# A change to a kernel

A Trainium2 kernel in Tile for eight cores. Each change is traced through the code before it is run; then its result is given, and at the end why.

## The inputs

From the reference program:

~~~python
D_MODEL = 2048
BATCH = 1
SEQ = 256
DEPTH = 2
GRID_W = 64
HEAD_DIM = 128
N_HEADS = 16
N_KV = 4
GROUP = N_HEADS // N_KV
Q_WIDTH = N_HEADS * HEAD_DIM
KV_WIDTH = N_KV * HEAD_DIM
AXIS_DIM = HEAD_DIM // 2
ROPE_THETA = 10000.0
Q_BLOCK = 128
N_FOURIER_GROUPS = 4
FOURIER_GROUP_DIM = 256
F_WIDTH = N_FOURIER_GROUPS * FOURIER_GROUP_DIM
IN_WIDTH = Q_WIDTH + 2 * KV_WIDTH + F_WIDTH
N_BRANCHES = 2
MEM_TOKENS = 256
X_HEADS = 4
X_HEAD_DIM = 128
X_WIDTH = X_HEADS * X_HEAD_DIM
D_FF = 5632
CONV_WIDTH = 3
EPS = 1e-6
kernel_name = "hybrid_gqa_fourier_memxattn_convffn_encoder"
_drawn_inputs = setup_float32
def setup_float32(seed: int = 0) -> dict:
    key = jax.random.key(0)
    ks = jax.random.split(key, 24)
    L = DEPTH
    def dense(k, shape, fan_in):
        return jax.random.normal(k, shape, jnp.float32) * (fan_in ** -0.5)
    def gain(k, shape):
        return 1.0 + 0.02 * jax.random.normal(k, shape, jnp.float32)
    return {
        'x': jax.random.normal(ks[0], (BATCH, SEQ, D_MODEL), jnp.float32),
        'mem': jax.random.normal(ks[1], (BATCH, MEM_TOKENS, D_MODEL), jnp.float32),
        'mix_pre_g': gain(ks[2], (L, D_MODEL)),
        'w_in': dense(ks[3], (L, D_MODEL, IN_WIDTH), D_MODEL),
        'q_norm_g': gain(ks[4], (L, HEAD_DIM)),
        'k_norm_g': gain(ks[5], (L, HEAD_DIM)),
        'w_attn_o': dense(ks[6], (L, Q_WIDTH, D_MODEL), Q_WIDTH),
        'w_four_o': dense(ks[7], (L, F_WIDTH, D_MODEL), F_WIDTH),
        'w_gate': dense(ks[8], (L, D_MODEL, N_BRANCHES * D_MODEL), D_MODEL),
        'b_gate': 0.01 * jax.random.normal(ks[9], (L, N_BRANCHES * D_MODEL), jnp.float32),
        'w_mix_o': dense(ks[10], (L, D_MODEL, D_MODEL), D_MODEL),
        'mix_post_g': gain(ks[11], (L, D_MODEL)),
        'xa_pre_g': gain(ks[12], (L, D_MODEL)),
        'mem_norm_g': gain(ks[13], (L, D_MODEL)),
        'w_xq': dense(ks[14], (L, D_MODEL, X_WIDTH), D_MODEL),
        'w_xkv': dense(ks[15], (L, D_MODEL, 2 * X_WIDTH), D_MODEL),
        'w_xo': dense(ks[16], (L, X_WIDTH, D_MODEL), X_WIDTH),
        'xa_post_g': gain(ks[17], (L, D_MODEL)),
        'ffn_pre_g': gain(ks[18], (L, D_MODEL)),
        'w_up': dense(ks[19], (L, D_MODEL, 2 * D_FF), D_MODEL),
        'conv_w': dense(ks[20], (L, CONV_WIDTH, 2 * D_FF), CONV_WIDTH),
        'conv_b': 0.01 * jax.random.normal(ks[21], (L, 2 * D_FF), jnp.float32),
        'w_down': dense(ks[22], (L, D_FF, D_MODEL), D_FF),
        'ffn_post_g': gain(ks[23], (L, D_MODEL)),
    }
def setup_float32(seed=0):
    import zlib
    import numpy as np
    out = dict(_drawn_inputs(seed))
    spreads = {}
    factors = {'q_norm_g': 8.0,
     'k_norm_g': 8.0,
     'b_gate': 8.0,
     'mix_post_g': 2.939,
     'xa_pre_g': 3.614,
     'xa_post_g': 3.38,
     'ffn_pre_g': 2.933,
     'conv_b': 6.088,
     'ffn_post_g': 4.243}
    for name, (base, spread) in spreads.items():
        noise = np.random.default_rng([zlib.crc32(name.encode()), seed]).standard_normal(out[name].shape)
        drawn = base * np.exp(spread * noise) if base else spread * noise
        out[name] = __import__('jax').numpy.asarray(drawn.astype(out[name].dtype))
    for name, factor in factors.items():
        out[name] = (out[name] * factor).astype(out[name].dtype)
    return out
def setup_inputs():
    return {k: jnp.asarray(v).astype(jnp.bfloat16) for k, v in setup_float32(0).items()}
~~~

## The kernel

This version passes the check below. Parts that the changes do not touch are left out, as marked.

~~~python
import numpy as np
import ml_dtypes
import concourse.bass as bass
from concourse import mybir
from concourse.replica_groups import get_cc_xor_peer_info
BF = mybir.dt.bfloat16
FP = mybir.dt.float16
F32 = mybir.dt.float32
ACT = mybir.ActivationFunctionType
ALU = mybir.AluOpType
AX = mybir.AxisListType
G8 = [list(range(8))]
D = 2048
L = 2
EPS = 1e-6
NW = 7
def input_shard_spec():
    A = ("core_a", "core_b", "hbm")
    return {
        "x": (None, A, None),
        "mem": (None, A, None),
        "w_attn_o": (None, None, A),
        "w_four_o": (None, None, A),
        "w_mix_o": (None, A, None),
        "w_xkv": (None, None, A),
        "w_down": (None, A, None),
    }
def _bf(a):
    return np.ascontiguousarray(np.asarray(a, np.float32).astype(ml_dtypes.bfloat16))
def _fp(a):
    return np.ascontiguousarray(np.asarray(a, np.float32).astype(np.float16))
def _consts():
    ident = np.eye(128)
    sel = np.zeros((128, 2, 32))
    for r in range(8):
        for p in range(16):
            for b in range(2):
                sel[r * 16 + p, b, b * 16 + p] = 1.0
    sel4 = np.zeros((128, 32))
    pat = np.zeros((128, 128))
    for i in range(128):
        sel4[i, i % 32] = 1.0
        pat[i, i // 8 * 8:i // 8 * 8 + 8] = 1.0 / D
    seq = 256
    rows = np.repeat(np.arange(seq // 64), 64).astype(np.float64)
    cols = np.tile(np.arange(64), seq // 64).astype(np.float64)
    inv = 1.0 / (10000.0 ** (np.arange(0, 64, 2) / 64.0))
    ang = np.stack([rows[:, None] * inv, cols[:, None] * inv], axis=1)
    c, s = np.cos(ang), np.sin(ang)
    ct = np.concatenate([c, c], axis=-1).reshape(seq, 128)
    st = np.concatenate([-s, s], axis=-1).reshape(seq, 128)
    rope = np.stack([ct, st], 1).reshape(2, 128, 2, 128).transpose(1, 0, 2, 3)
    n = np.arange(256)
    th = 2 * np.pi * ((n[:, None] * n[None, :]) % 256) / 256
    C, S = np.cos(th) / 16, np.sin(th) / 16
    cs = np.concatenate([C, S], 1).reshape(2, 128, 512).transpose(1, 0, 2)
    dh = np.stack([np.stack([C[:, h * 128:h * 128 + 128], -S[:, h * 128:h * 128 + 128]], 1) for h in range(2)])
    dh = dh.reshape(2, 2, 128, 2, 128).transpose(0, 2, 1, 3, 4)
    dh[1] = dh[1][:, ::-1].copy()
    E = np.zeros((128, 2, 128))
    for q in range(4):
        for h in range(2):
            E[48 + 4 * (L - 1) + q, h, 2 * q + h::8] = 1.0
    wide = np.zeros((128, 136))
    for i in range(128):
        wide[i, 8 * (i % 16) + 7] = 1.0
    fb = np.concatenate([pat, rope.reshape(128, 512)], 1)
    hb = np.concatenate([ident, sel4, sel.reshape(128, 64), sel.reshape(128, 64) * 0.5, E.reshape(128, 256), wide,
                         cs.reshape(128, 1024), dh[0].reshape(128, 512), dh[1].reshape(128, 512)], 1)
    return np.ascontiguousarray(fb.astype(np.float32)), _fp(hb)
def kernel(tc, ins, outs):
    nc = tc.nc
    KF, KH = _consts()
    pid = nc.sync.partition_id()
    hp = pid // 2
    with (
        tc.sbuf_pool(name="cst", bufs=1) as cst,
        tc.sbuf_pool(name="wts", bufs=NW) as wts,
        tc.sbuf_pool(name="act", bufs=1) as sb,
        tc.sbuf_pool(name="act2", bufs=2) as sb2,
        tc.psum_pool(name="ps", bufs=3) as pp,
        tc.psum_pool(name="pd", bufs=5) as pdp,
        tc.manual_schedule(engines={mybir.EngineType.PE, mybir.EngineType.SP}),
    ):
        def psum(shape, dt=F32):
            return pp.tile(shape, dt, name="ps", tag="ps")
        def psum_d(shape):
            return pdp.tile(shape, F32, name="pd", tag="pd")
        zz = cst.tile([128, 128], BF, name="zz")
        nc.vector.memset(zz[:], 0.0)
        def warm(n):
            pw = psum_d([128, 512])
            for _ in range(n):
                nc.tensor.matmul(pw[:].rearrange("p (a c) -> p a c", a=4), zz[:], zz[:].unsqueeze(1).to_broadcast([128, 4, 128]), start=True, stop=True)
        LNEXP, GELU = 6, 11
        tab = {"set": None, "load": None, "ops": []}
        def after(i, j, cls=mybir.DependencyClass.NoSync):
            tc.add_manual_dep(i.ins, j.ins.name, mybir.DependencyInfo(cls, mybir.DependencyReason.DATA), reason="order")
        def act(out, in_, func, **kw):
            need = LNEXP if func in (ACT.Ln, ACT.Exp) else GELU
            if need != tab["set"]:
                ld = nc.scalar.add_instruction(mybir.InstLoadActFuncSet(
                    name=nc.get_next_instruction_name(), engine=mybir.EngineType.Activation, act_func_set_id=need))
                for o in tab["ops"]:
                    after(ld, o)
                tab.update(set=need, load=ld, ops=[])
            i = nc.scalar.activation(out, in_, func, **kw)
            after(i, tab["load"])
            tab["ops"].append(i)
            return i
        def evict(i, out, in_):
            if i % 2 == 0:
                return nc.vector.tensor_copy(out, in_)
            return nc.scalar.copy(out, in_)
        xs = cst.tile([128, 512], BF, name="xs")
        ms = cst.tile([128, 512], BF, name="ms")
        fb = cst.tile([128, 640], F32, name="fb")
        hb = cst.tile([128, 1704 + 512], FP, name="hb")
        grow = cst.tile([56, 512], BF, name="grow")
        qgr = cst.tile([1, 512], BF, name="qgr")
        bgr = cst.tile([4, 256], BF, name="bgr")
        cwr = cst.tile([16, 704], BF, name="cwr")
        dfb, dhb = nc.inline_tensor(KF, "k_fb"), nc.inline_tensor(KH, "k_hb")
        nc.vector.memset(grow[:], 0.0)
        def grow_load(eng, i):
            n_ = ("mix_pre_g", "xa_pre_g", "ffn_pre_g", "mem_norm_g", "mix_post_g", "xa_post_g", "ffn_post_g")[i]
            eng(grow[8 * i:8 * i + 8, :], ins[n_].rearrange("l (q c) -> (l q) c", q=4))
        nc.sync.dma_start(out=xs[:], in_=ins["x"][0].flatten().rearrange("(p c) -> p c", p=128))
        grow0 = cst.tile([8, 512], BF, name="grow0")
        nc.scalar.dma_start(out=hb[:, 0:288], in_=dhb[:, 0:288])
        nc.scalar.dma_start(out=grow0[:], in_=ins["mix_pre_g"].rearrange("l (q c) -> (l q) c", q=4))
        nc.scalar.dma_start(out=qgr[:, 0:256], in_=ins["q_norm_g"].rearrange("l d -> (l d)").unsqueeze(0))
        nc.scalar.dma_start(out=qgr[:, 256:512], in_=ins["k_norm_g"].rearrange("l d -> (l d)").unsqueeze(0))
        epst = cst.tile([128, 1], F32, name="epst")
        nc.vector.memset(epst[:], EPS)
        ones_h = cst.tile([1, 128], FP, name="ones_h")
        nc.vector.memset(ones_h[:], 1.0)
        mean1 = cst.tile([128, 128], BF, name="mean1")
        nc.vector.memset(mean1[:], 1.0 / D)
        sel4s = cst.tile([128, 32], F32, name="sel4s")
        pat = fb[:, 0:128]
        rope = fb[:, 128:640].rearrange("p (b s d) -> p b s d", b=2, s=2)
        identh, sel4 = hb[:, 0:128], hb[:, 128:160]
        sel, selh = (hb[:, o:o + 64].rearrange("p (b c) -> p b c", b=2) for o in (160, 224))
        Em = hb[:, 288:544].rearrange("p (n c) -> p n c", n=2)
        wide = hb[:, 544:680]
        cs = hb[:, 680:1704].rearrange("p (b c) -> p b c", b=2)
        dh = hb[:, 1704:2216].rearrange("p (c s d) -> p c s d", c=2, s=2)
        stream = []
        def wdma(out, in_, gate=None):
            i = nc.sync.dma_start(out=out, in_=in_)
            if len(stream) >= 7:
                after(i, stream[-4], mybir.DependencyClass.Sync)
            if gate is not None:
                after(i, gate, mybir.DependencyClass.Sync)
            stream.append(i)
        def wtile():
            return wts.tile([128, 4096], BF, name="w", tag="w")
        def cols_into(t, o, src, c0, w, gate, bs=range(4)):
            for b in bs:
                wdma(t[:, b::4, o:o + w], src[:, bass.ds(c0, w)].rearrange("(q p b) c -> b p q c", q=4, p=128)[b], gate)
        def rows_load(src, nk, w, gate=None):
            t = wtile()[:, 0:nk * w].rearrange("p (k c) -> p k c", k=nk)
            n = 1024 // w if w < 1024 else 0
            if n:
                for i in range(0, nk, n):
                    wdma(t[:, i:i + n, :], src[128 * i:128 * (i + n), :].rearrange("(k p) c -> p k c", p=128), gate)
            else:
                for i in range(nk):
                    r = min(128, src.shape[0] - 128 * i)
                    if r < 128:
                        for c in range(0, w, 1024):
                            wdma(t[r:128, i, c:c + 1024], src[128 * i - 128 + r:128 * i, c:c + 1024], gate)
                    for c in range(0, w, 1024):
                        wdma(t[0:r, i, c:c + 1024], src[128 * i:128 * i + r, c:c + 1024], gate)
            return t
        W = {}
        def load(l, name, gate=None, bs=range(4)):
            if name == "qkv":
                t = sb.tile([128, 16, 384], BF, name="wqkv") if bs[0] == 0 else W[l, name]
                for b in bs:
                    for o, c0, w in ((0, pid * 256, 256), (256, hp * 128 + pid % 2 * 512 + 2048, 128)):
                        cols_into(t, o, ins["w_in"][l], c0, w, gate, [b])
            elif name == "u":
                t = wtile()[:, 0:2048].rearrange("p (k c) -> p k c", k=16)
                cols_into(t, 0, ins["w_in"][l], pid * 128 + 3072, 128, gate)
            elif name in ("gf", "ga"):
                src, c0 = {"gf": ("w_gate", pid * 256 + 2048), "ga": ("w_gate", pid * 256)}[name]
                t = wtile().rearrange("p (k c) -> p k c", k=16)
                cols_into(t, 0, ins[src][l], c0, 256, gate)
            elif name == "fo":
                t = rows_load(ins["w_four_o"][l], 8, 256, gate)
            elif name == "ao":
                t = rows_load(ins["w_attn_o"][l], 16, 256, gate)
            elif name == "mx":
                t = rows_load(ins["w_mix_o"][l], 2, 2048, gate)
            elif name == "xkv":
                t = xkv
                for z in (l,):
                    for q in range(0, 4, 2):
                        for b in range(2):
                            wdma(t[:, z, 4 * (q + b):4 * (q + b) + 4, :],
                                 ins["w_xkv"][z][512 * (q + b):512 * (q + b) + 512, :].rearrange("(p b) c -> p b c", p=128), gate)
            elif name[:2] == "xq":
                hh = int(name[2])
                t = wtile().rearrange("p (k c) -> p k c", k=8)
                for q in range(2):
                    r0 = 512 * (2 * hh + q)
                    for b in range(0, 4, 2):
                        wdma(t[:, 4 * q + b:4 * q + b + 2, :], ins["w_xq"][l][r0:r0 + 512, :].rearrange("(p b) c -> p b c", p=128)[:, b:b + 2, :], gate)
            elif name[:2] == "xo":
                hh = int(name[2])
                t = rows_load(ins["w_xo"][l][256 * hh:256 * hh + 256, :], 2, 2048, gate)
            elif name[:2] == "up":
                i = int(name[2])
                c0 = pid * 704 + 5632 * (i % 2)
                if i < 2:
                    t = wtile().rearrange("p (k c) -> p k c", k=16)
                    cols_into(t, 0, ins["w_up"][l], c0, 256, gate)
                else:
                    t = wtile()[:, 0:8 * 448].rearrange("p (k c) -> p k c", k=8)
                    q0 = i // 2 * 2 - 2
                    for b in range(4):
                        wdma(t[:, b::4, :], ins["w_up"][l][:, bass.ds(c0 + 256, 448)].rearrange("(q p b) c -> b p q c", q=4, p=128)[b][:, q0:q0 + 2, :], gate)
            else:
                i = int(name[2])
                t = rows_load(ins["w_down"][l][256 * i:min(704, 256 * i + 256), :], 2, 2048, gate)
            W[l, name] = t
        def loads(l, names, gate=None):
            for n in names.split():
                if l < L:
                    load(l, n, gate)
        gT_ = cst.tile([128, 4, 56], F32, name="gT_")
        gT0 = cst.tile([128, 4, 8], F32, name="gT0")
        def gains_T(rows, n, out):
            pg = psum([128, 4, n])
            for b in range(4):
                nc.tensor.matmul(pg[:, b, :], rows[:, b::4], identh[0:n, 0:n], start=True, stop=True)
            nc.vector.tensor_copy(out[:], pg[:])
        def gt(n, l):
            return gT0[:, :, 4 * l:4 * l + 4] if n == 0 else gT_[:, :, 8 * n + 4 * l:8 * n + 4 * l + 4]
        qg = cst.tile([128, 2, L, 128], F32, name="qg")
        bgt = cst.tile([128, 2, 4], F32, name="bgt")
        cw = cst.tile([128, 6, 16], F32, name="cw")
        cw5 = cst.tile([128, 8], F32, name="cw5")
        def late_loads():
            ld = nc.sync.dma_start
            ld(fb[:, 128:640], dfb[:, 128:640])
            ld(ms[:], ins["mem"][0].flatten().rearrange("(p c) -> p c", p=128))
            for i in range(1, 7):
                grow_load(ld, i)
            ld(hb[:, 680:1704], dhb[:, 680:1704])
            ld(bgr[:], ins["b_gate"].rearrange("l (z c) -> (l z) c", z=2)[:, bass.ds(pid * 256, 256)])
            ld(dh, dhb[:, bass.ds(pid % 2 * 512 + 1704, 512)].rearrange("p (c s d) -> p c s d", c=2, s=2))
            ld(cwr[0:12, :], ins["conv_w"].rearrange("l t (g c) -> (l t g) c", g=2)[:, bass.ds(pid * 704, 704)])
            ld(cwr[12:16, :], ins["conv_b"].rearrange("l (g c) -> (l g) c", g=2)[:, bass.ds(pid * 704, 704)])
        def last_loads():
            nc.sync.dma_start(out=fb[:, 0:128], in_=dfb[:, 0:128])
            nc.sync.dma_start(out=hb[:, 288:680], in_=dhb[:, 288:680])
        def qk_gains():
            pq = psum([128, 512])
            nc.tensor.matmul(pq[:], ones_h[:], qgr[:], start=True, stop=True)
            nc.scalar.copy(qg[:].rearrange("p z l d -> p (z l d)"), pq[:])
        def rope_tab(l):
            rt = sb.tile([128, 2, 2, 2, 128], F32, name="rt")
            rk = sb.tile([128, 2, 2, 128], F32, name="rk")
            for g in range(2):
                c, s_ = (rt[:, :, i, 0, :] if g == 0 else rk[:, i] for i in range(2))
                nc.gpsimd.tensor_tensor(c, rope[:, :, 0, :], qg[:, g, l, :].unsqueeze(1).to_broadcast([128, 2, 128]), op=ALU.mult)
                g_ = qg[:, g, l, :].rearrange("p (a h i) -> p a h i", a=2, h=2)
                for hf in range(2):
                    for tb in range(2):
                        o, r = (t.rearrange("p (a h i) -> p a h i", a=2, h=2) for t in (s_[:, tb], rope[:, tb, 1, :]))
                        nc.gpsimd.tensor_tensor(o[:, :, hf, :], r[:, :, hf, :], g_[:, :, 1 - hf, :], op=ALU.mult)
            for tb in range(2):
                nc.gpsimd.tensor_copy(rt[:, tb, :, 1, :], rt[:, tb, :, 0, :])
            return rt, rk
        def small_params():
            pb = psum([128, 2, 4])
            for j in range(2):
                nc.tensor.matmul(pb[:, j, :], bgr[:, 128 * j:128 * j + 128], identh[0:4, 0:4], start=True, stop=True)
            nc.vector.tensor_scalar(bgt[:], pb[:], 0.5, None, op0=ALU.mult)
            pc = psum([128, 6, 16])
            for i in range(5):
                nc.tensor.matmul(pc[:, i, :], cwr[:, 128 * i:128 * i + 128], identh[0:16, 0:16], start=True, stop=True)
            for o in range(2):
                nc.tensor.matmul(pc[64 * o:64 * o + 64, 5, :], cwr[:, 640:704], identh[0:16, 0:16], start=True, stop=True, tile_position=(0, 64 * o))
            nc.vector.tensor_copy(cw[:], pc[:])
            for o in range(2):
                nc.vector.tensor_copy(cw5[64 * o:64 * o + 64, :], cw[64 * o:64 * o + 64, 5, o:16:2])
        def post_gain_row():
            pg = psum([128, 256])
            for h in range(2):
                nc.tensor.matmul(pg[:], Em[32:56, h, :], grow[32:56, 256 * h:256 * h + 256], start=h == 0, stop=h == 1)
            t = sb.tile([128, 256], BF, name="gb2", tag="U")
            nc.scalar.copy(t[:], pg[:])
            return t
        gg = cst.tile([128, 4, 4 * L], F32, name="gg")
        def gain_products():
            nc.vector.tensor_tensor(gg[:], gT_[:, :, 32:40], gT_[:, :, 8:16], op=ALU.mult)
        def bt(r, n):
            return r.unsqueeze(1).to_broadcast([128, n, 32])
        def norm_T(xv, gt, split=False, order=None):
            pb = [psum([128, 2, 128]) for _ in range(2)]
            pt = [t[:].rearrange("p b (t q) -> p b q t", q=4) for t in pb]
            S = psum([128, 32])
            y2 = [sb2.tile([128, 2, 4, 32], BF, name="y2n") for _ in range(2)]
            t = sb2.tile([128, 4, 4, 32], F32, name="tT", tag="t")
# ... lines 309 to 320 left out
            rn = sb2.tile([128, 32], F32, name="rn")
# ... lines 322 to 324 left out
            for b in range(4):
                h = sb2.tile([128, 4, 32], FP, name=f"hT{b}")
# ... lines 327 to 332 left out
            xT = sb2.tile([128, 4, 4, 32], F32, name="xT")
            for c in range(2):
                nc.scalar.copy(xT[:, :, 2 * c:2 * c + 2], pt[c].rearrange("p b q t -> p q b t"))
            w3 = sb2.tile([128, 3, 32], F32, name="w3")
            nc.scalar.copy(w3[:, 2, :], S[:])
            nc.vector.tensor_tensor(t[:].rearrange("p b q t -> p (b q) t"), t[:].rearrange("p b q t -> p (b q) t"), bt(rn[:], 16), op=ALU.mult)
            for b in range(4):
                h = sb2.tile([128, 4, 32], FP, name=f"hT{b}")
# ... lines 341 to 345 left out
        def gather(sets):
            es, vs = [], []
            for hs, name, pool in sets:
                es.append([pool.tile([128, 8, 4, 32], FP, name=f"h_{name}{b}", tag=f"{name}{b}") for b in range(4)])
                vs += [e[:].rearrange("p r q t -> p r (q t)") for e in es[-1]]
            hs = [h for z in sets for h in z[0]]
            with tc.collective(replica_groups=G8, shared_outs=vs, sems=len(vs)) as cc:
                incs = [cc.remote_dma_broadcast_einops(v, h[:].rearrange("p q t -> p (q t)"), remote_sem=cc.sems[n], repeat="R p f -> S p R f")
                        for n, (v, h) in enumerate(zip(vs, hs))]
                for n, v in enumerate(vs):
                    cc.wait_inc(cc.sems[n], incs[n], acquire=[v])
            return es
        def sumsq(ys):
            ss = sb2.tile([128, 2], F32, name="ss")
            for i, y in enumerate(ys):
                sq = sb.tile([128, 256], BF, name="sq")
                nc.scalar.activation(sq[:], y, ACT.Square, accum_out=ss[:, i:i + 1])
            return [ss[:, 0:1], ss[:, 1:2]]
        def residual_last(y, gb, xc):
            ss = sb2.tile([128, 1], F32, name="ss")
            sq = sb.tile([128, 256], BF, name="sq")
            nc.scalar.activation(sq[:], y, ACT.Square, accum_out=ss[:])
            z = sb2.tile([128, 256], F32, name="zl", tag="t")
# ... lines 369 to 372 left out
            r = sb2.tile([128, 1], F32, name="rs")
            act(r[:], pm[:], ACT.Ln, bias=epst[:])
            act(r[:], r[:], ACT.Exp, scale=-0.5)
            xo = sb2.tile([128, 256], BF, name="xo")
            nc.vector.scalar_tensor_tensor(xo[:], z[:], r[:], xc[:], op0=ALU.mult, op1=ALU.add)
            yield xo
        def straight(xT):
            xh = sb.tile([128, 4, 4, 32], FP, name="xh", tag="qkT")
# ... lines 381 to 385 left out
            xc = sb.tile([128, 512], F32, name="xc", tag="qk")
            nc.scalar.copy(xc[:], px[:])
            xb = [sb.tile([128, 256], F32, name=f"xb{b}", tag=("qkT", "xg")[b]) for b in range(2)]
# ... lines 389 to 394 left out
        def bq(g, q):
            return g[:, :, q].unsqueeze(2).to_broadcast([128, 4, 32])
        def pre_scale(eng, xT, g, dt):
            xg = sb.tile([128, 4, 4, 32], dt, name="xg", tag="xg")
            for q in range(4):
                eng.tensor_tensor(xg[:, q], xT[:, q], bq(g, q), op=ALU.mult)
            return xg
        def stats_T(steps, emit, gb, xT, w3, gbg=None, on_zg=None, on_ln=None, on_red=None):
            pyT = [psum_d([128, 2, 4, 32]), psum([128, 2, 4, 32])]
            S1, S2 = psum([128, 32]), psum([128, 2, 32])
            z = sb2.tile([128, 4, 4, 32], F32, name="z", tag="t")
            y2 = [sb.tile([128, 4, 32], BF, name=f"y2{q}") for q in range(4)]
            p2 = [sb.tile([128, 4, 2, 32], BF, name=f"p2{q}") for q in range(4)]
            ysb = [sb.tile([128, 4, 32], F32, name=f"ysb{q}") for q in range(4)]
            zg = [sb.tile([128, 4, 32], FP, name=f"zg{q}") for q in range(4)] if on_zg is not None else None
# ... lines 410 to 429 left out
            ln = sb2.tile([128, 32], F32, name="ln")
            rr = sb2.tile([128, 2, 32], F32, name="rr")
# ... lines 432 to 436 left out
            w3n = sb2.tile([128, 3, 32], F32, name="w3")
            mul = nc.vector.tensor_tensor(w3[:, 0:2], S2[:], rr[:], op=ALU.mult)
            red = nc.vector.tensor_reduce(w3n[:, 2, :], w3[:].rearrange("p k t -> p t k"), axis=AX.X, op=ALU.add)
            rn = sb2.tile([128, 32], F32, name="rn")
# ... lines 441 to 445 left out
        def next_x(eng, z, rr, xT):
            xn = sb2.tile([128, 4, 4, 32], F32, name="xT")
            o = xn[:].rearrange("p q b t -> p (q b) t")
            eng.tensor_tensor(o, z[:].rearrange("p q b t -> p (q b) t"), bt(rr[:, 0], 16), op=ALU.mult)
            eng.tensor_tensor(xn[:], xn[:], xT[:], op=ALU.add)
            return xn
        def next_h(z, rr, xT, g, rn, order):
            mul, red = order
            xn = sb2.tile([128, 4, 4, 32], F32, name="xT")
            v = sb2.tile([128, 4, 4, 32], F32, name="v", tag="t2")
            hs, last = [], None
            for c in ((0, 1), (2,), (3,)):
# ... lines 458 to 465 left out
                for b in c:
                    h = sb2.tile([128, 4, 32], FP, name=f"hT{b}")
# ... lines 468 to 470 left out
        def reduce_scatter(head, nh, tail, mid=None):
            rc = [sb.tile([128, 2, 512], FP, name=f"rc{q}", tag=f"rc{q}") for q in range(4)]
            ys = [sb.tile([128, 2, 512], FP, name=f"ys{q}", tag=f"ys{q}") for q in range(4)]
# ... lines 474 to 480 left out
                for p in parts:
                    ps_ = pre.get(p)
                    if ps_ is None:
                        ps_ = psum_d([128, 512])
                        head(ps_, *p)
                    tail(ps_, *p)
                    q, b = p
                    evict(b, ys[q][:, b, :], ps_[:])
                    if b == 1:
                        incs.append(cc.remote_dma_broadcast_einops(rc[q][:], ys[q][:], remote_sem=cc.sems[q], rearrange="R (S p) b f -> S (R p) b f"))
                for q in range(4):
                    cc.wait_inc(cc.sems[q], incs[q], acquire=[rc[q][:]])
                if mid is not None:
                    mid()
            return rc
        def sum_T(rc, selm):
            def emit(q, out):
                for b in range(4):
                    for tb in range(2):
                        mm = nc.tensor.matmul(out[:, b, 16 * tb:16 * tb + 16], rc[q][:, tb, b::4], selm[:, 0, 0:16], start=True, stop=True)
                        if q == 2 and b + tb == 0:
                            got[0] = mm
            return emit
        def finish_layers(head, nh, tail, gb, xb):
            rc = [sb.tile([128, 2, 512], FP, name=f"rl{g}", tag=f"rc{g}") for g in range(4)]
            ys = [sb.tile([128, 2, 512], FP, name=f"yl{g}", tag=f"ys{g}") for g in range(4)]
            rv, yv = ([t[:] for t in z[:3]] + [z[3][:, i:i + 1] for i in range(2)] for z in (rc, ys))
            eo = [sb.tile([128, 8, 256], BF, name=f"eo{b}", tag=f"eh{b}") for b in range(2)]
            parts = [(q, b) for b in range(2) for q in range(4)]
            outp = [(0, 0, 128), (1, 0, 64), (1, 64, 128)]
            dest = [eo[b][i:j] for b, i, j in outp]
            with tc.collective(replica_groups=G8, shared_outs=rv + dest, sems=8) as cc:
                pre, incs, res = {}, [], {}
                for p in parts[:nh]:
                    pre[p] = psum_d([128, 512])
                    head(pre[p], *p)
                def sums(b):
                    gs = ((0, 1), (2, 3, 4))[b]
                    for g in gs:
                        cc.wait_inc(cc.sems[g], incs[g], acquire=[rv[g]])
                    py = psum([128, 256])
                    for q in range(4):
                        for h in range(2):
                            nc.tensor.matmul(py[:], wide[:, 7 - 2 * q - h:135 - 2 * q - h], rc[2 * b + q // 2][:, q % 2, 256 * h:256 * h + 256],
                                             start=q + h == 0, stop=q + h == 4)
                    res[b] = residual_last(py[:], gb, xb[b])
                    next(res[b])
                def send(b):
                    return [cc.remote_dma_broadcast_einops(dest[k], res[b][i:j, :], remote_sem=cc.sems[5 + k], repeat="R p f -> S p R f")
                            for k, (b_, i, j) in enumerate(outp) if b_ == b]
                for n, p in enumerate(parts):
                    ps_ = pre.get(p)
                    if ps_ is None:
                        ps_ = psum_d([128, 512])
                        head(ps_, *p)
                    tail(ps_, *p)
                    q, b = p
                    g = 2 * b + q // 2
                    evict(q, ys[g][:, q % 2, :], ps_[:])
                    if n == 7:
                        ag = send(0)
                    if q % 2 == 1 or g == 3:
                        k = g if n < 7 else 4
                        incs.append(cc.remote_dma_broadcast_einops(rv[k], yv[k], remote_sem=cc.sems[k], rearrange="R (S p) b f -> S (R p) b f"))
                    if n == 5:
                        sums(0)
                    if n == 6:
                        res[0] = next(res[0])
                sums(1)
                res[1] = next(res[1])
                ag += send(1)
                for k in range(3):
                    cc.wait_inc(cc.sems[5 + k], ag[k], acquire=[dest[k]])
            dst = outs[0][0].rearrange("(r b t) (j c) -> b (t j) r c", b=2, t=16, j=8)
            for k, (b, i, j) in enumerate(outp):
                (nc.sync, nc.sync, nc.scalar)[k].dma_start(out=dst[b, i:j], in_=dest[k])
        load(0, "qkv", None, (0, 1))
        warm(6)
        hT, hTl, xT, w3 = norm_T(xs, gt(0, 0), split=True)
        nc.vector.tensor_scalar(sel4s[:], sel4, 128.0 ** -0.5, None, op0=ALU.mult)
        hall, hlo = gather([(hT, "hall", sb2), (hTl, "rc", sb)])
        late_loads()
        loads(0, "u gf ga")
        qk_gains()
        warm(8)
        ropes = rope_tab(0)
        kva, vm = [None] * L, [None] * L
        xkv = cst.tile([128, 2, 16, 128], BF, name="xkv")
        kvl = [None] * L
        def mem_kv(l):
            kvl[l] = sb.tile([128, 256], FP, name=f"kvl{l}", tag="kvl")
            pk = psum([128, 256])
            for b in range(4):
                for q in range(4):
                    nc.tensor.matmul(pk[:], xkv[:, l, 4 * q + b, :], memT[b][:, :, q, :], start=b + q == 0, stop=b + q == 6)
            return nc.scalar.copy(kvl[l][:], pk[:])
        def mem_kv_send(l, cc, sem):
            return cc.remote_dma_broadcast_einops(kva[l][:], kvl[l][:], remote_sem=sem, repeat="R p f -> S p R f")
        def kva_tile(l):
            kva[l] = cst.tile([128, 8, 256], FP, name=f"kva{l}", tag="kva")
            return kva[l][:]
        def mem_v(l, order):
            vm[l] = cst.tile([128, 2, 512], FP, name=f"vm{l}", tag="vm")
            for m in range(2):
                pv = psum([128, 512], FP)
                for hd in range(4):
                    nc.tensor.transpose(pv[:, hd * 128:hd * 128 + 128], kva[l][:, 4 + hd, m * 128:m * 128 + 128], identh)
                after(nc.vector.tensor_copy(vm[l][:, m, :], pv[:]), order)
        def xq_proj(l, xg):
            w = [W[l, "xq0"], W[l, "xq1"]]
            pq = psum([128, 4, 32])
            for hd in range(4):
                for q in range(4):
                    for b in range(4):
                        nc.tensor.matmul(pq[:, hd, :], w[q // 2][:, 4 * (q % 2) + b, 128 * hd:128 * hd + 128], xg[:, q, b, :],
                                         start=q + b == 0, stop=q + b == 6)
            t = sb.tile([128, 4, 32], FP, name="qxT")
            nc.vector.tensor_copy(t[:], pq[:])
            return t
        got = [None]
        def share(cc, sem, dst, src):
            for arm in tc.SwitchCoreId([mybir.EngineType.Pool], n=128):
                for to in (get_cc_xor_peer_info(arm.logical, 1), get_cc_xor_peer_info(arm.logical, 0)):
                    cc.remote_dma(dst[:, arm.logical % 2], src, remote_sem=sem, pid=to.peer_pid, routing_id=to.peer_routing_id, dma_engine_mask=to.peer_dma_mask)
            cc.wait_inc(sem, 32, acquire=[dst[:, 0], dst[:, 1]])
        def swap(cc, sem, dst, src):
            for arm in tc.SwitchCoreId([mybir.EngineType.Pool], n=128):
                to = get_cc_xor_peer_info(arm.logical, 1)
                cc.remote_dma(dst, src, remote_sem=sem, pid=to.peer_pid, routing_id=to.peer_routing_id, dma_engine_mask=to.peer_dma_mask)
            cc.wait_inc(sem, 16, acquire=[dst])
        for l in range(L):
            NS = 2 if l == 0 else 1
            w_qkv, w_u = W[l, "qkv"], W[l, "u"]
            pA = [psum_d([128, 384]) for _ in range(2)]
            passes = [hall] + ([hlo] if l == 0 else [])
            for n, hh in enumerate(passes):
                for b in range(4):
                    for tb in range(2):
                        for q in range(4):
                            for j in range(4):
                                nc.tensor.matmul(pA[tb][32 * j:32 * j + 32, :], hh[b][:, 4 * tb + j, q, :], w_qkv[:, 4 * q + b, :],
                                                 start=n + b + q == 0, stop=n == len(passes) - 1 and b + q == 6, tile_position=(0, 32 * j))
            ef = sb.tile([128, 8, 256], FP, name="ef", tag="ef")
            ea = [sb.tile([128, 8, 256], FP, name=f"eh{h}", tag=f"eh{h}") for h in range(2)]
            U = [sb.tile([128, 256], FP, name=f"U{c}", tag=("U", "Up")[c]) for c in range(2)]
            memT = [sb2.tile([128, 8, 4, 32], FP, name=f"m{b}", tag=f"hall{b}") for b in range(4)]
            memv = [e[:].rearrange("p r q t -> p r (q t)") for e in memT]
            kv = sb.tile([128, 2, 256], F32, name="kv")
            xk = sb.tile([128, 256], F32, name="xk")
            sc_ = 128.0 ** -0.5
            with tc.collective(replica_groups=G8, shared_outs=[ef[:], ea[0][:], ea[1][:]] + [kva_tile(l), U[1][:], kv[:, 0], kv[:, 1]] + memv, sems=7) as cc:
                for tb in range(2):
                    evict(tb, xk[:, 128 * tb:128 * tb + 128], pA[tb][:, 256:384])
                share(cc, cc.sems[6], kv, xk[:])
                V = sb.tile([128, 2, 128], FP, name="V")
                qk = sb.tile([128, 2, NS, 3, 128], FP, name="qk", tag="qk")
                rt, rk = ropes
                def norm_rope(src, cos, sin, dst):
                    ss = sb2.tile([128, 2], F32, name="ssq")
                    for z in range(2):
                        junk = sb2.tile([128, 128], BF, name="junk")
                        nc.scalar.activation(junk[:], src[:, 128 * z:128 * z + 128], ACT.Square, accum_out=ss[:, z:z + 1])
                    t1 = sb2.tile([128, 256], F32, name="t1", tag="t")
                    t2 = sb2.tile([128, 256], F32, name="t2", tag="t2")
                    nc.vector.tensor_tensor(t1[:], src, cos, op=ALU.mult)
                    s4, r4, o4 = (t.rearrange("p (a h i) -> p a h i", h=2, i=32) for t in (src, sin, t2[:]))
                    for hf in range(2):
                        nc.vector.tensor_tensor(o4[:, :, hf, :], s4[:, :, 1 - hf, :], r4[:, :, hf, :], op=ALU.mult)
                    act(ss[:], ss[:], ACT.Ln, bias=epst[:], scale=1.0 / 128)
                    act(ss[:], ss[:], ACT.Exp, scale=-0.5)
                    nc.vector.tensor_tensor(t1[:], t1[:], t2[:], op=ALU.add)
                    t13 = t1[:].rearrange("p (z d) -> p z d", z=2)
                    r_ = ss[:].unsqueeze(2).to_broadcast([128, 2, 128])
                    if l == 0:
                        nc.vector.tensor_tensor(t13, t13, r_, op=ALU.mult)
                        nc.vector.tensor_copy(dst(0), t13)
                        nc.vector.tensor_tensor(dst(1), t13, dst(0), op=ALU.subtract)
                    else:
                        nc.vector.tensor_tensor(dst(0), t13, r_, op=ALU.mult)
                for tb in range(2):
                    norm_rope(pA[tb][:, 0:256], rt[:, tb, 0].rearrange("p z d -> p (z d)"), rt[:, tb, 1].rearrange("p z d -> p (z d)"),
                              lambda n: qk[:, tb, n, 0:2, :])
                pu = psum_d([128, 256])
                for b in range(4):
                    for q in range(4):
                        nc.tensor.matmul(pu[:], w_u[:, 4 * q + b, :], hall[b][:, :, q, :], start=b + q == 0, stop=b + q == 6)
                nc.scalar.copy(U[0][:], pu[:])
                swap(cc, cc.sems[4], U[1][:], U[0][:])
                norm_rope(kv[:, 0], rk[:, 0].rearrange("p t d -> p (t d)"), rk[:, 1].rearrange("p t d -> p (t d)"), lambda n: qk[:, :, n, 2, :])
                nc.scalar.copy(V[:].rearrange("p t d -> p (t d)"), kv[:, 1])
                if l == 0:
                    loads(0, "xkv fo ao mx")
                th = sb.tile([128, 2, 2, 256], FP, name="th", tag="ys2")
                def gate(z, j):
                    pg = psum_d([128, 256])
                    w = W[l, ("ga", "gf")[z]]
                    for b in range(4):
                        for q in range(4):
                            nc.tensor.matmul(pg[:], w[:, 4 * q + b, 128 * j:128 * j + 128], hall[b][:, :, q, :], start=b + q == 0, stop=b + q == 6)
                    return pg
                def gate_act(pg, z, j):
                    act(th[:, z, j, :], pg[:], ACT.Tanh, bias=bgt[:, j, 2 * l + z:2 * l + z + 1], scale=0.5)
                pgs = {}
                pgs[1, 0] = gate(1, 0)
                if l == 0:
                    gains_T(grow, 56, gT_)
                    gain_products()
                    small_params()
                    xg = pre_scale(nc.gpsimd, xT, gt(1, 0), FP)
                    memh = norm_T(ms, gt(3, 0))
                incm = [cc.remote_dma_broadcast_einops(v, h[:].rearrange("p q t -> p (q t)"), remote_sem=cc.sems[5], repeat="R p f -> S p R f")
                        for v, h in zip(memv, memh)]
                cc.wait_inc(cc.sems[5], sum(incm), acquire=memv)
                pgs[1, 1] = gate(1, 1)
                Y = sb.tile([128, 2, 256], FP, name="Y", tag="ys0")
                for tb in range(2):
                    py = psum([128, 256])
                    for c in range(2):
                        nc.tensor.matmul(py[:], U[c][:, 128 * tb:128 * tb + 128], dh[:, c].rearrange("p s d -> p (s d)"), start=c == 0, stop=c == 1)
                    evict(1, Y[:, tb, :], py[:])
                qkT = sb.tile([128, NS, 3, 256], FP, name="qkT", tag="qkT")
                for z in range(3):
                    pt = psum([128, NS, 256], FP)
                    for n in range(NS):
                        for tb in range(2):
                            nc.tensor.transpose(pt[:, n, 128 * tb:128 * tb + 128], qk[:, tb, n, z, :], identh)
                    evict(z, qkT[:, :, z, :], pt[:])
                prods = ((0, 0), (0, 1), (1, 0)) if l == 0 else ((0, 0),)
                Pb, dgr = [], []
                for hd in range(2):
                    psc = psum([128, 2, 256])
                    for tb in range(2):
                        for n, (a_, b_) in enumerate(prods):
                            nc.tensor.matmul(psc[:, tb, :], qkT[:, a_, hd, 128 * tb:128 * tb + 128], qkT[:, b_, 2, :], start=n == 0, stop=n == len(prods) - 1)
                    nm = sb2.tile([128, 2], F32, name="nm")
                    nc.vector.tensor_reduce(nm[:], psc[:], axis=AX.X, op=ALU.max)
                    nc.vector.tensor_scalar(nm[:], nm[:], -sc_, None, op0=ALU.mult)
                    P = sb2.tile([128, 2, 256], FP, name="P")
                    sm = sb2.tile([128, 2], F32, name="sm")
# ... lines 720 to 722 left out
                    dg = sb2.tile([128, 2, 128], FP, name="dgr")
# ... lines 724 to 726 left out
                    dgr.append(dg)
                pgs[0, 0] = gate(0, 0)
                pf = psum([128, 256])
                for tb in range(2):
                    for z in range(2):
                        nc.tensor.matmul(pf[:], Y[:, tb, 128 * z:128 * z + 128], cs[:, tb, 256 * z:256 * z + 256], start=tb + z == 0, stop=tb + z == 2)
                fo = sb.tile([128, 256], FP, name="fo")
                nc.vector.tensor_copy(fo[:], pf[:])
                incf = cc.remote_dma_broadcast_einops(ef[:], fo[:], remote_sem=cc.sems[2], repeat="R p f -> S p R f")
                ao = [sb.tile([128, 256], FP, name=f"aoh{h}") for h in range(2)]
                incs = []
                for hd in range(2):
                    PT = sb2.tile([128, 2, 256], FP, name="PT")
# ... lines 740 to 744 left out
                    if hd == 0:
                        pgs[0, 1] = gate(0, 1)
                    po = psum([128, 256])
                    for m in range(2):
# ... lines 749 to 765 left out
                mg = sb.tile([128, 2, 2, 8, 16], FP, name="mg")
                m2 = sb.tile([128, 2, 256], F32, name="m2", tag="ys1")
# ... lines 768 to 778 left out
                for j in range(2):
                    m1 = sb2.tile([128, 256], F32, name="m1", tag="cv0")
# ... lines 781 to 787 left out
            def mix_mm(j0, j1):
                def f(ps_, q, b):
                    for j in range(j0, j1):
                        nc.tensor.matmul(ps_[:], mg[:, j, b, :, :].rearrange("p r t -> p (r t)"), w_mx[:, j, 512 * q:512 * q + 512], start=j == 0, stop=j == 1)
                return f
            sx = []
            def mid():
                qxT_ = qxT if l > 0 else xq_proj(l, xg)
                psx0 = psum([128, 256])
                for hd in range(4):
                    nc.tensor.matmul(psx0[32 * hd:32 * hd + 32, :], qxT_[:, hd, :], kva[l][:, hd, :], start=True, stop=True, tile_position=(0, 32 * hd))
                t = sb.tile([128, 256], F32, name="sx", tag="ef")
                sx.append(t)
                sx.append(nc.vector.tensor_copy(t[:], psx0[:]))
# ... lines 802 to 804 left out
            def xq_mm(q, zq):
                for b in range(4):
                    for hd in range(4):
                        nc.tensor.matmul(pqT[hd][:], w_xq[q // 2][:, 4 * (q % 2) + b, 128 * hd:128 * hd + 128], zq[:, b, :],
                                         start=b + q == 0, stop=b + q == 6)
            ri = sb.tile([128, 32], F32, name="ri")
            col = sb.tile([128, 4], F32, name="col")
            jk = sb.tile([128, 32], F32, name="jk")
            jk2 = sb.tile([128, 32], F32, name="jk2")
            sxr = sb.tile([128, 256], F32, name="sxr", tag="eh0")
            def inv_col(ln):
                act(ri[:], ln[:], ACT.Exp, scale=0.5)
                nc.vector.tensor_tensor_reduce(jk[:], ri[:], sel4, 1.0, 0.0, ALU.mult, ALU.add, col[:, 0:1])
            def scale_x(rr, red):
                after(nc.vector.tensor_scalar(sxr[:], sx[0][:], col[:, 0:1], None, op0=ALU.mult), red)
                nc.vector.tensor_tensor(jk2[:], rr[:, 0], sel4s[:], op=ALU.mult)
# ... lines 821 to 823 left out
            qT = sb.tile([128, 4, 32], FP, name="qT")
# ... lines 825 to 832 left out
            sc = sb.tile([128, 256], F32, name="scx", tag="eh1")
# ... lines 834 to 836 left out
            P = sb2.tile([128, 256], FP, name="P")
            sm = sb2.tile([128, 1], F32, name="smx")
            act(P[:], sc[:], ACT.Exp, bias=col[:, 3:4], scale=col[:, 2:3], accum_out=sm[:])
            nc.vector.reciprocal(sm[:], sm[:])
            dgx = sb.tile([128, 128], FP, name="dgx")
# ... lines 842 to 847 left out
            PTx = sb.tile([128, 2, 128], FP, name="PTx")
# ... lines 849 to 853 left out
            ox = sb.tile([128, 4, 32], FP, name="ox")
            nc.vector.tensor_copy(ox[:], pox[:])
            w_xo = [W[l, "xo0"], W[l, "xo1"]]
            def xo_mm(q, out):
                for b in range(4):
                    for hd in range(4):
                        nc.tensor.matmul(out[:, b, :], w_xo[hd // 2][:, hd % 2, 512 * q + b:512 * q + 512:4], ox[:, hd, :],
                                         start=hd == 0, stop=hd == 3)
# ... lines 862 to 870 left out
            gT = sb.tile([128, 6, 2, 8, 16], FP, name="gT")
# ... lines 872 to 874 left out
            def cwv(i, o, tap):
                c = 6 * l + 2 * tap + o if tap < 3 else 12 + 2 * l + o
                return cw5[:, c // 2:c // 2 + 1] if i == 5 else cw[:, i, c:c + 1]
            def conv(ps_, i, o):
                t = sb2.tile([128, 256], F32, name=f"cv{o}", tag=f"cv{o}")
                nc.scalar.activation(t[:], ps_[:], ACT.Identity, bias=cwv(i, o, 3), scale=cwv(i, o, 1))
                nc.vector.scalar_tensor_tensor(t[:, 1:256], ps_[:, 0:255], cwv(i, o, 0), t[:, 1:256], op0=ALU.mult, op1=ALU.add)
                nc.vector.scalar_tensor_tensor(t[:, 0:255], ps_[:, 1:256], cwv(i, o, 2), t[:, 0:255], op0=ALU.mult, op1=ALU.add)
                return t
            def up_w(i, o, q, b, n):
                if i < 2:
                    return w_up[o][:, 4 * q + b, 128 * i:128 * i + n]
                return w_up[2 + 2 * (q // 2) + o][:, 4 * (q % 2) + b, 128 * i - 256:128 * i - 256 + n]
            def up_mm(ps_, i, o, b):
                for q in range(4):
                    nc.tensor.matmul(ps_[:], up_w(i, o, q, b, 128), hall[b][:, :, q, :], start=b + q == 0, stop=b + q == 6)
            def gated(i, n, tg, tv):
                gl = sb2.tile([128, 256], F32, name="gl")
                act(gl[0:n], tg[0:n, :], ACT.Gelu_apprx_tanh)
                nc.vector.tensor_tensor(
                    gT[0:n, i, :, :, :], gl[0:n].rearrange("p (r b t) -> p b r t", r=8, b=2),
                    tv[0:n].rearrange("p (r b t) -> p b r t", r=8, b=2), op=ALU.mult)
# ... lines 897 to 900 left out
            def narrow():
                pu = psum_d([128, 256])
                for b in range(4):
                    for q in range(4):
                        for o in range(2):
                            nc.tensor.matmul(pu[64 * o:64 * o + 64, :], up_w(5, o, q, b, 64), hall[b][:, :, q, :],
                                             start=b + q == 0, stop=b + q == 6, tile_position=(0, 64 * o))
                t = conv(pu, 5, 0)
                va = sb2.tile([128, 256], F32, name="cv1", tag="cv1")
                nc.vector.tensor_copy(va[0:64, :], t[64:128, :])
                gated(5, 64, t, va)
# ... lines 912 to 924 left out
            def down_mm(blocks):
                def f(ps_, q, b):
                    for i in blocks:
                        nc.tensor.matmul(ps_[:], gT[:, i, b, :, :].rearrange("p r t -> p (r t)"), w_dn[i // 2][:, i % 2, 512 * q:512 * q + 512],
                                         start=i == 0, stop=i == 4)
                return f
# ... lines 931 to 936 left out
            else:
# ... lines 938 to 940 left out
                loads(l + 1, "gf", got[0])
                loads(l + 1, "ga fo ao xkv mx xq0 xq1 xo0 xo1", lg)
                hall, = gather([(hT, "hall", sb2)])
                xg = pre_scale(nc.vector, xT, gt(1, l + 1), FP)
# ... lines 945 to 947 left out
~~~

## The check

Each version is built for the chip and then run in the instruction-level simulator with its race detector on. The run must end, and the outputs must be finite and agree with the reference within bounds. A version can fail by a data race, a semaphore race, a deadlock, NaN or inf, wrong values, a read of memory that it has not written, or a refusal by the build. The simulator fills memory that was never written with NaN and refuses most reads of bytes that still belong to an earlier tile. Tile gives a tile its slot at its first write; tiles of one tag take their slots in the order in which the code first writes them, while other ready work may be reordered; a deadlock over slots is found when the kernel is built. The race detector takes semaphore waits and drains, with what follows from them, as order. Queue order serves between TensorE's matmuls and transposes, except in the row-tile case below; on another engine it does not order a compute instruction's write after an earlier compute instruction's read, whatever the distance. It also counts as data races, when nothing orders them, two engines on one PSUM bank and 32-partition quadrant, reads included; two matmuls from different row tiles of one tiling mode into one bank and quadrant; and two Pool instructions in which different Q7 cores both read or both write the same 16 partitions, the cores being counted from each operand's start partition. A wait on an engine's compute instruction covers its earlier compute instructions. Most reads of SBUF or PSUM bytes last written under another tensor's name are refused, padding included.

## Change 1, to the kernel above

~~~diff
--- before.py
+++ after.py
@@ -13,7 +13,7 @@
 D = 2048
 L = 2
 EPS = 1e-6
-NW = 7
+NW = 8
 def input_shard_spec():
     A = ("core_a", "core_b", "hbm")
     return {
@@ -195,12 +195,9 @@
             elif name == "mx":
                 t = rows_load(ins["w_mix_o"][l], 2, 2048, gate)
             elif name == "xkv":
-                t = xkv
-                for z in (l,):
-                    for q in range(0, 4, 2):
-                        for b in range(2):
-                            wdma(t[:, z, 4 * (q + b):4 * (q + b) + 4, :],
-                                 ins["w_xkv"][z][512 * (q + b):512 * (q + b) + 512, :].rearrange("(p b) c -> p b c", p=128), gate)
+                t = sb.tile([128, 16, 128], BF, name="xkv")
+                for q in range(4):
+                    wdma(t[:, 4 * q:4 * q + 4, :], ins["w_xkv"][l][512 * q:512 * q + 512, :].rearrange("(p b) c -> p b c", p=128), gate)
             elif name[:2] == "xq":
                 hh = int(name[2])
                 t = wtile().rearrange("p (k c) -> p k c", k=8)
@@ -565,14 +562,13 @@
         warm(8)
         ropes = rope_tab(0)
         kva, vm = [None] * L, [None] * L
-        xkv = cst.tile([128, 2, 16, 128], BF, name="xkv")
         kvl = [None] * L
         def mem_kv(l):
             kvl[l] = sb.tile([128, 256], FP, name=f"kvl{l}", tag="kvl")
             pk = psum([128, 256])
             for b in range(4):
                 for q in range(4):
-                    nc.tensor.matmul(pk[:], xkv[:, l, 4 * q + b, :], memT[b][:, :, q, :], start=b + q == 0, stop=b + q == 6)
+                    nc.tensor.matmul(pk[:], W[l, "xkv"][:, 4 * q + b, :], memT[b][:, :, q, :], start=b + q == 0, stop=b + q == 6)
             return nc.scalar.copy(kvl[l][:], pk[:])
         def mem_kv_send(l, cc, sem):
             return cc.remote_dma_broadcast_einops(kva[l][:], kvl[l][:], remote_sem=sem, repeat="R p f -> S p R f")
@@ -625,8 +621,8 @@
             U = [sb.tile([128, 256], FP, name=f"U{c}", tag=("U", "Up")[c]) for c in range(2)]
             memT = [sb2.tile([128, 8, 4, 32], FP, name=f"m{b}", tag=f"hall{b}") for b in range(4)]
             memv = [e[:].rearrange("p r q t -> p r (q t)") for e in memT]
-            kv = sb.tile([128, 2, 256], F32, name="kv")
-            xk = sb.tile([128, 256], F32, name="xk")
+            kv = sb.tile([128, 2, 256], F32, name="kv", tag="rc0")
+            xk = sb.tile([128, 256], F32, name="xk", tag="ys1")
             sc_ = 128.0 ** -0.5
             with tc.collective(replica_groups=G8, shared_outs=[ef[:], ea[0][:], ea[1][:]] + [kva_tile(l), U[1][:], kv[:, 0], kv[:, 1]] + memv, sems=7) as cc:
                 for tb in range(2):
~~~

### Trace

1. The hunks, in order.
- `NW = 8`: pool `wts` (tag `w`, 8192 B a slot) gets one more slot.
- `load`, name "xkv": destination becomes a fresh `sb.tile([128, 16, 128], BF, name="xkv")`, one slot, filled by four DMAs.
- The constant `xkv` of [128, 2, 16, 128] leaves `cst`.
- `mem_kv` reads `W[l, "xkv"][:, 4 * q + b, :]`.
- `kv` takes tag `rc0`, and `xk` takes tag `ys1`.

2. Space. The eighth slot adds 8192 B. The constant leaves with 2·16·128·2 = 8192 B, and the new tile adds 4096 B. `kv` gives back 2048 B and `xk` 1024 B. Growth is 1024 B, but is the total near the limit?
- `cst`, printed tiles: zz 256, xs and ms 2048, fb 2560, hb 4432 (4448 padded), grow, qgr and grow0 3072, bgr 512, cwr 1408, epst 32, ones_h and mean1 512, sel4s 128, gT_ 896, gT0 128, qg 2048, bgt and cw5 64, cw 384, gg 128, kva 4096, vm 2048. Sum 24768.
- `wts`: 8·8192 = 65536.
- `sb`: wqkv 12288, rt 4096, rk 2048, U and Up 1024, sq 512, qkT 3072, qk 3072, xg 1024, y2 1024, p2 2048, ysb 2048, zg 1024, rc 8192, ys 8192, ef 4096, eh 8192, kvl 512, qxT 256, V 512, xkv 4096, fo 512, aoh 1024, mg 1024, ri, jk and jk2 384, col 32, qT 256, dgx 256, PTx 512, ox 256, gT 3072. Sum 74656.
- `sb2`, one copy: y2n 512, t 2048, rn 128, hT 1024, xT 2048, w3 384, ss 32, hall 8192, xo 512, rs 32, ln 128, rr 256, t2 2048, ssq 32, junk 256, nm 32, P 1024, sm 32, dgr 512, PT 1024, cv0 and cv1 2048, smx 32, gl 1024. Sum 23360, twice 46720.

The total is 211680 B. The Trainium skill's SBUF page gives 224 KiB active less 16 KiB of descriptor scratch, which is 212992 B. About 1312 B remain. Left-out lines might declare a tile, so this closes only for the printed ones.

3. The xkv load. Do the four DMAs give the old bytes? The old q ran over 0, 2 and b over 0, 1, so `q + b` was 0, 1, 2, 3. The new q runs 0, 1, 2, 3 directly. For q = 0 rows 0..511 go to chunks 0..3; for q = 3 rows 1536..2047 go to chunks 12..15. The row map `(p b) c -> p b c` is unchanged: p = 128, b = 4. `stream` still grows by four, so the `stream[-4]` gates fall on the same neighbours.

4. Reader of xkv. `mem_kv` indexes `4 * q + b`, 0 to 15, against `memT[b][:, :, q, :]`. The stationary operand is [128, 128] BF in SBUF, as before. `W[0, "xkv"]` is set by `loads(0, "xkv fo ao mx")`, and `W[1, "xkv"]` by `loads(l + 1, "ga fo ao xkv mx ...", lg)` at the end of layer 0. The calls of `mem_kv` lie in left-out lines. Each layer makes its own `kva_tile(l)` and its own `memT`, which fits a call with the current layer. Under that name every byte is written before the read.

5. One slot for xkv: can layer 1's load wait for ever? It waits for the layer 0 matmuls of `mem_kv`. These depend on `memT` and on the layer 0 load. SP issues in code order, and the layer 1 load comes after everything in layer 0's attention. PE is in code order too, so those matmuls do not sit behind a matmul that needs layer 1's weights. No cycle forms there.

6. Eight weight slots. Does a longer rotation upset the SP queue? A `wtile()` waits for the user eight tiles back instead of seven. A weaker wait adds no edge to a cycle. Release of a slot still covers all its readers, so a DMA ahead of time lands in a free slot.

7. `kv` on `rc0`, layer 0. Writers of that slot in code order: `hlo[0]` (2048 B, from `gather` with name "rc"), then `kv` (2·256·4 = 2048 B), then the `reduce_scatter` tiles.
- `hlo[0]` is last read by the second pass of the `pA` matmuls.
- `kv` is a shared output, so a core must not be written by its peer until its own second pass is done. `kv[:, 0], kv[:, 1]` are listed in `shared_outs`, which is where the collective learns of the slot. The peer's send waits on that.
- Could the readiness wait close a cycle? The second pass needs only `hlo` and `w_qkv`, both from before this collective. It needs nothing from inside it.

8. `kv`, later. Its reads are `norm_rope(kv[:, 0], ...)` and the copy of `kv[:, 1]` to `V`, both inside the collective. The next tenant is `rc0` of `reduce_scatter`, made afterwards. In layer 1 the previous tenant is the feed-forward `rc0`, read by `sum_T` matmuls before the next `gather`. `share` writes both halves: `dst[:, arm.logical % 2]` from the core and from its xor peer, and `cc.wait_inc(sem, 32, ...)` needs both sends of 16. Nothing is read unwritten and no other name's bytes remain in the 2048 B.

9. `xk` on `ys1`. The order of tenants is `xk`, `m2`, `ys1` of the mix, `ys1` of the feed-forward, then `xk` of layer 1. `evict` fills columns 0..127 on VectorE and 128..255 on ScalarE, and `share` sends all 256. The write order agrees with the code.

10. The sharper question: `m2` is written in the same collective that sends `xk`. Are the sends finished reading? The arrival wait covers what this core received, including its own copy, but not directly its send to the peer. `xk` is an operand of `cc.remote_dma`, so the tile's release depends on that accessor, and `m2` as the slot's next tenant waits for the release. The old code depended on the same mechanism when layer 1 rewrote the single `xk`, only much later. The sends need nothing from `m2`, so the wait can be met. The first write of `m2` is in left-out lines, so its distance is not known; the slot dependency does not rest on distance.

11. Other sharers. `th` is on `ys2`, `Y` on `ys0`, and the other `hlo` tiles on `rc1` to `rc3`. None is live in `rc0` or `ys1` with `kv` or `xk`. `finish_layers` takes `rc0` and `ys1` again only after the last layer's reads. PSUM use is unchanged.

12. Weighing. No fault follows from the printed lines. The riskiest new access is the reuse of `xk`'s bytes by `m2` inside one collective, closed by `share(cc, cc.sems[6], kv, xk[:])` making the sends accessors that the slot's release must cover. Next is space, with about 1312 B to spare. The forecast is that the check is passed; a refusal for space or a race on `ys1` is the residual risk.

Verdict before the run: it passes the check (chance of passing: 77 in 100).

### Result

The version passed the check.

## Why change 1 passed

A near version was refused by the build:

~~~text
ValueError: Not enough space for pool "act2" with 45.625 kb per partition, max_allocated=0 in MemoryType.SB. There was 39.75 kb per partition left
Pool allocated at kernel.py:91
~~~

From that version to this one:

~~~diff
--- before.py
+++ after.py
@@ -196,10 +196,7 @@
                 t = rows_load(ins["w_mix_o"][l], 2, 2048, gate)
             elif name == "xkv":
-                t = xkv
-                for z in (l,):
-                    for q in range(0, 4, 2):
-                        for b in range(2):
-                            wdma(t[:, z, 4 * (q + b):4 * (q + b) + 4, :],
-                                 ins["w_xkv"][z][512 * (q + b):512 * (q + b) + 512, :].rearrange("(p b) c -> p b c", p=128), gate)
+                t = sb.tile([128, 16, 128], BF, name="xkv")
+                for q in range(4):
+                    wdma(t[:, 4 * q:4 * q + 4, :], ins["w_xkv"][l][512 * q:512 * q + 512, :].rearrange("(p b) c -> p b c", p=128), gate)
             elif name[:2] == "xq":
                 hh = int(name[2])
@@ -566,5 +563,4 @@
         ropes = rope_tab(0)
         kva, vm = [None] * L, [None] * L
-        xkv = cst.tile([128, 2, 16, 128], BF, name="xkv")
         kvl = [None] * L
         def mem_kv(l):
@@ -573,5 +569,5 @@
             for b in range(4):
                 for q in range(4):
-                    nc.tensor.matmul(pk[:], xkv[:, l, 4 * q + b, :], memT[b][:, :, q, :], start=b + q == 0, stop=b + q == 6)
+                    nc.tensor.matmul(pk[:], W[l, "xkv"][:, 4 * q + b, :], memT[b][:, :, q, :], start=b + q == 0, stop=b + q == 6)
             return nc.scalar.copy(kvl[l][:], pk[:])
         def mem_kv_send(l, cc, sem):
@@ -626,6 +622,6 @@
             memT = [sb2.tile([128, 8, 4, 32], FP, name=f"m{b}", tag=f"hall{b}") for b in range(4)]
             memv = [e[:].rearrange("p r q t -> p r (q t)") for e in memT]
-            kv = sb.tile([128, 2, 256], F32, name="kv")
-            xk = sb.tile([128, 256], F32, name="xk")
+            kv = sb.tile([128, 2, 256], F32, name="kv", tag="rc0")
+            xk = sb.tile([128, 256], F32, name="xk", tag="ys1")
             sc_ = 128.0 ** -0.5
             with tc.collective(replica_groups=G8, shared_outs=[ef[:], ea[0][:], ea[1][:]] + [kva_tile(l), U[1][:], kv[:, 0], kv[:, 1]] + memv, sems=7) as cc:
~~~

It holds because all but 1024 B of the 8192 B for the eighth weight slot is recovered elsewhere, and those 1024 B fit in what was spare. Space was the closest risk.

The near version's diff shows no `NW` hunk, so it already had `NW = 8`. Its message says that `act2` needs 45.625 KiB (46720 B) and finds 39.75 KiB (40704 B) left, so it was short by 6016 B. `cst`, `wts` and `act` are opened before `act2`, so savings there enlarge what is left for it.

The differing lines save:
- 4096 B: the two-layer constant `xkv` of 8192 B becomes one 4096 B tile, `sb.tile([128, 16, 128], BF, name="xkv")`.
- 3072 B: `kv` moves to tag `rc0` (2048 B) and `xk` to `ys1` (1024 B), slots that already exist.

Together that is 7168 B, so 47872 B are left for 46720 B, 1152 B spare. Neither saving alone covers 6016 B. The rule, that a pool must fit in what is left, comes from the message.

The sharing is safe on the printed lines. `kv` is a shared output and `hlo[0]`'s matmuls precede it. `xk` is an operand of `share`'s sends, so its slot's release covers them before `m2`. The single `xkv` tile is refilled by the layer 1 load, after layer 0's matmuls. The build reported no deadlock over slots, and the simulator run no race or refused read, in these.

The trace in hindsight. The deciding step is 2, the space sum. Its `sb2` total of 46720 B matches the message's 45.625 KiB exactly, and its growth of 1024 B recounts.

Its remainder, "About 1312 B remain", repeated in step 12 as "about 1312 B to spare", is false: the message's figures give 40704 + 7168 - 46720 = 1152 B. The 160 B between are in unprinted tiles or a reserve, and step 2 did limit itself to printed ones.

The remaining counts hold. Steps 4, 5 and 10 leaned on left-out lines for the calls of `mem_kv` and the first write of `m2`. The pass settles these for the simulator only; it does not settle the chip.

To carry over. When a change adds a slot to a large pool and pays for it by shrinking or retagging other tiles, sum every pool opened before the last one in bytes, and check that each reused slot's earlier readers, remote sends included, are covered by the slot's release.
